# A change to a kernel

A Trainium2 kernel in raw Bass. Each change is traced through the code before it is run; then its result is given, and at the end why.

## The inputs

From the reference program:

~~~python
D_MODEL = 1024
BATCH = 1
SEQ = 512
DEPTH = 1
N_META = 16
CONV_WIDTH = 3
D_CONV = D_MODEL
CONV_GROUPS = 16
SB_HEAD_DIM = 64
SB_HEADS = 16
D_ATTN = SB_HEADS * SB_HEAD_DIM
N_BRANCH = 2
D_IN = 3 * D_CONV + 3 * D_ATTN + N_BRANCH * D_MODEL
D_FF = 2816
Q_BLOCK = 128
RMS_EPS = 1e-6
CHUNK = 64
SSM_WIDTH = 1024
SSM_GROUP = 16
SSM_GROUPS = SSM_WIDTH // SSM_GROUP
SSM_STATE = 64
DT_MIN = 1e-3
DT_MAX = 1e-1
MLA_HEADS = 16
QK_NOPE = 64
QK_ROPE = 32
V_HEAD = 64
Q_LORA = 256
KV_LORA = 256
MLA_WIDTH = MLA_HEADS * V_HEAD
ROPE_BASE = 10000.0
EPS = 1e-6
IN_SPLITS = (SSM_WIDTH, SSM_WIDTH, Q_LORA, KV_LORA, QK_ROPE, MLA_WIDTH, D_MODEL, D_MODEL)
IN_WIDTH = sum(IN_SPLITS)
_drawn_inputs = setup_inputs
def setup_inputs(seed=0):
    out = dict(first_inputs(seed))
    for name, value in second_inputs(seed + 1).items():
        if name != "x":
            out[name + "_2"] = value
    return out
def setup_inputs(seed=0):
    import zlib
    import numpy as np
    out = dict(_drawn_inputs(seed))
    spreads = {}
    factors = {'b_gate': 8.0,
     'b_ada_2': 6.686,
     'g_pre_2': 8.0,
     'ssm_log_dt_2': 34.12,
     'ssm_a_re_2': 64.0,
     'ssm_a_im_2': 24.296,
     'ssm_b_re_2': 36.664,
     'ssm_b_im_2': 37.4,
     'ssm_c_re_2': 35.4,
     'ssm_c_im_2': 37.784,
     'b_glu_2': 62.835,
     'g_q_norm_2': 8.0,
     'g_kv_norm_2': 8.0,
     'g_post_2': 50.31}
    for name, (base, spread) in spreads.items():
        noise = np.random.default_rng([zlib.crc32(name.encode()), seed]).standard_normal(out[name].shape)
        drawn = base * np.exp(spread * noise) if base else spread * noise
        out[name] = __import__('jax').numpy.asarray(drawn.astype(out[name].dtype))
    for name, factor in factors.items():
        out[name] = (out[name] * factor).astype(out[name].dtype)
    return out
~~~

## The kernel

This version passes the check below. Parts that the changes do not touch are left out, as marked.

~~~python
from contextlib import ExitStack
import concourse.bass as bass
from concourse import mybir
import numpy as np
F32 = mybir.dt.float32
F32R = mybir.dt.float32r
I32 = mybir.dt.int32
ALU = mybir.AluOpType
ACT = mybir.ActivationFunctionType
AX = mybir.AxisListType
P = 128
D = 1024
# ... lines 13 to 15 left out
L1 = META + SEQ
HALF = L1 // 2
# ... lines 18 to 59 left out
SCORE = 1440
DIAGONAL = [(0, P), (512 + 80, P), (1024, P), (1296, P), (1008, META)]
KPAD = 5 * P
# ... lines 63 to 65 left out
SUB = 8
# ... lines 67 to 102 left out
def as_lin(x):
    return x if isinstance(x, Lin) else Lin(x)
def val(x):
    return as_lin(x).value
# ... lines 107 to 129 left out
def halves(ap):
    return ap.rearrange("p (h t) -> p h t", h=2)
def build(nc, weights, cond, params, tokens, bmat, cmat, positions, out):
    ctx = ExitStack()
    with ctx:
        def sem(name):
            return ctx.enter_context(nc.semaphore(name))
        BASE = 16512
        def sb(name, shape, offset, dt=F32):
            return nc.alloc_sbuf_tensor_at(name, shape, dt, offset=BASE + offset)
        UNIT = DT * L1 * 4
        WH = sb("WH", [P, SPLIT, JOB], 0, F32R)
        WL = sb("WL", [P, SPLIT, JOB], 16384, F32R)
        WR = sb("WR", [P, RAW, JOB], 32768)
        U = [40960 + UNIT * k for k in range(9)]
        def act_tile(name, unit, dt=F32R):
            return sb(name, [P, DT * L1], U[unit], dt)
        XH, XL = act_tile("XH", 0), act_tile("XL", 1)
        YH, YL = act_tile("YH", 2), act_tile("YL", 3)
        OH, OL = act_tile("OH", 4), act_tile("OL", 5)
        MH, ML = act_tile("MH", 6), act_tile("ML", 7)
        H = act_tile("H", 2, F32)
        F = act_tile("F", 3, F32)
        FH = sb("FH", [P, FT * SEQ], U[3], F32R)
        FL = sb("FL", [P, FT * SEQ], U[3] + FT * SEQ * 4, F32R)
        F2 = sb("F2", [P, DT * SEQ], U[0])
        X0 = act_tile("X0", 2, F32)
        A0 = U[6]
        LH = sb("LH", [P, SCORE], A0, F32R)
        LL = sb("LL", [P, SCORE], A0 + 4 * SCORE, F32R)
# ... lines 160 to 173 stand in the diff
        VT = sb("VT", [P, L1], M1 + 2112)
        CV = sb("CV", [P, L1], M1 + 4224)
# ... lines 176 to 181 stand in the diff
        STAGE = sb("STAGE", [P, 2, P], M2 + 1024)
        NTRI = sb("NTRI", [P, P], M2 + 2048, F32R)
        NONE = sb("NONE", [P, P], M2 + 2560, F32R)
        CR = sb("CR", [P, 16], M2 + 3072)
        CHL = sb("CHL", [P, DT, 2], M2 + 3136, F32R)
        MST = sb("MST", [48, P], M2 + 1024)
        NP = params.shape[1]
        PRM = sb("PRM", [P, NP], M2 + 3360)
        M3 = -(-(M2 + 3360 + NP * 4) // 32) * 32
        MB = sb("MB", [P, 24], M3)
        GG = sb("GG", [P, 16], M3 + 96)
        MROW = sb("MROW", [P, 4 * P], M3 + 160)
        assert M3 + 160 + 2048 <= 212800
        V = [40960 + 16384 * k for k in range(9)]
        assert V[8] == 172032
        def tile2(name, unit, dt=F32R):
            return sb(name, [P, DT * S2], V[unit], dt)
        X2H, X2L = tile2("X2H", 0), tile2("X2L", 1)
        US = sb("US", [P, GROUPS, NC], V[2])
        SZS = tile2("SZS", 3, F32)
        YG = tile2("YG", 4, F32)
        OMH, OML = tile2("OMH", 0), tile2("OML", 1)
        OM = tile2("OM", 6, F32)
        SGM = tile2("SGM", 7, F32)
# ... lines 206 to 215 left out
        SA1 = sb("SA1", [P, L1], M1 + 4224)
# ... lines 217 to 237 left out
        place, at6 = places(V[6], M1)
# ... lines 239 to 247 left out
        PWI = place("PWI", [P, PAIRS, SUB + 1])
        RVR = place("RVR", [P, PAIRS, SUB])
        RVI = place("RVI", [P, PAIRS, SUB])
# ... lines 251 to 288 left out
        RO = place("RO", [P, S2])
# ... lines 290 to 305 left out
        J = [nc.alloc_psum_tensor(f"J{s}", [P, 1024], F32) for s in range(2)]
        Z = nc.alloc_psum_tensor("Z", [P, 1536], F32)
        ZT = nc.alloc_psum_tensor("ZT", [P, 512], F32)
        PTB = [Z[:, 1024:1536], ZT[:]]
        YP = Z[:, 1024:1536]
        JV = [halves(j[:])[:, :, 0:HALF] for j in J]
        JK = [halves(j[:])[:, :, 0:HALFK] for j in J]
        def sums(half):
            return halves(Z[:, 0:1024])[:, :, 0:half]
        g_pre, g_mix, g_pref, g_ffn, b_gate, cw_mix, cw_ffn = (PARAM[k] for k in (
            "g_pre_mix", "g_post_mix", "g_pre_ffn", "g_post_ffn", "b_gate", "conv_w_mix", "conv_w_ffn"))
        (a_bada, a_gpre2, a_gpost2, a_glat, a_bglu, a_are, a_aim, a_ldt, a_d, a_inv, a_sgn) = (PARAM[k] for k in (
            "b_ada", "g_pre_2", "g_post_2", "g_lat", "b_glu", "a_re", "a_im", "log_dt", "ssm_d", "inv_freq", "sign"))
        in_landed = sem("in_landed")
        x_landed = sem("x_landed")
        h_landed = sem("h_landed")
        w_landed = [sem(f"w_landed{s}") for s in range(RAW)]
        w_hi = sem("w_hi")
        w_lo = sem("w_lo")
        job_done = sem("job_done")
        read_out = [sem(f"read_out{s}") for s in range(2)]
        consts = sem("consts")
        const_r = sem("const_r")
        zeroed = sem("zeroed")
        zeroed_act = sem("zeroed_act")
        c_lo = sem("c_lo")
        sq_done = sem("sq_done")
        sq_summed = sem("sq_summed")
        r_step = sem("r_step")
        r_ready = sem("r_ready")
        xf_ready = sem("xf_ready")
        xh_ready = sem("xh_ready")
        xl_ready = sem("xl_ready")
# ... lines 339 to 344 stand in the diff
        lf_masked = sem("lf_masked")
        lf_hi = sem("lf_hi")
        lf_lo = sem("lf_lo")
        cum_done = sem("cum_done")
        a_exp = sem("a_exp")
        a_masked = sem("a_masked")
        a_hi = sem("a_hi")
        a_lo = sem("a_lo")
        pv_done = sem("pv_done")
        o_hi = sem("o_hi")
        vt_done = sem("vt_done")
        v_hi = sem("v_hi")
        conv_step = sem("conv_step")
        y_hi = sem("y_hi")
        y_lo = sem("y_lo")
        gate_step = sem("gate_step")
        mf_ready = sem("mf_ready")
        m_hi = sem("m_hi")
        m_lo = sem("m_lo")
        u_copied = sem("u_copied")
        fconv_step = sem("fconv_step")
        gelu_done = sem("gelu_done")
        f_hi = sem("f_hi")
        f_lo = sem("f_lo")
# ... lines 369 to 446 left out
        def _(sp):
# ... lines 448 to 507 left out
            def load_us(half):
                for k in range(2):
                    sp.wait_ge(u_stored[k], val(16 * (2 * half + 2)))
                g = slice(half * GROUPS // 2, (half + 1) * GROUPS // 2)
# ... lines 512 to 588 left out
        def _(pe):
            def job(n, t, xh, xl, ready=None, before=0, start=0, half=HALF):
# ... lines 591 to 595 left out
                for k in range(8):
                    w = slice(k * P, (k + 1) * P)
# ... lines 598 to 605 left out
            def real(n, t):
# ... lines 607 to 609 left out
                for k in range(8):
                    w = slice(k * P, (k + 1) * P)
# ... lines 612 to 631 left out
                pe.wait_ge(mod_landed, 16)
                pe.transpose(ZT[:, 0:48], MST[:], IDENT[0:48, 0:48]).then_inc(mod_turned, 1)
            def sum_squares(q, first, last, half=HALF):
                q = as_lin(q)
                pe.wait_ge(sq_done, val(q + 1))
                for h in range(2):
                    mm = pe.matmul(Z[:, 512 * h:512 * h + half], ONES[:],
                                   SQ[:, q % 2, h * half:(h + 1) * half], start=first, stop=last,
                                   skip_group_check=True)
                mm.then_inc(sq_summed, 1)
            def last_squares(q, half=HALF):
                for first, src, ready, count in ((True, SA1, sq_summed, q), (False, SQ[:, q % 2], sq_done, q + 1)):
                    pe.wait_ge(ready, val(count))
                    for h in range(2):
                        mm = pe.matmul(Z[:, 512 * h:512 * h + half], ONES[:], src[:, h * half:(h + 1) * half],
                                       start=first, stop=not first, skip_group_check=True)
                mm.then_inc(sq_summed, 1)
            pe.wait_ge(consts, 3)
            for m in range(DT):
                sum_squares(Q_PRE + m, m == 0, m == DT - 1)
            def scores(h):
                h = as_lin(h)
                r = slice(64 * (h % 2), 64 * (h % 2) + 64)
                if positive(h):
# ... lines 656 to 665 stand in the diff
                pe.wait_ge(lf_lo, val(h + 1))
                for kt, t0, w, c in PIECES:
                    for jt, u0, v, d in PIECES:
                        a, b = max(t0, u0, P * jt), min(t0 + w, u0 + v)
                        if jt < kt or a >= b:
                            continue
                        for ls in (LH, LL):
                            mm = pe.matmul(Z[:, c + a - t0:c + b - t0], (NTRI if jt == kt else NONE)[:],
                                           ls[:, d + a - u0:d + b - u0], start=False, stop=True,
                                           skip_group_check=True)
                mm.then_inc(cum_done, 1)
            def values(h, t):
                h, t = as_lin(h), as_lin(t)
                pe.wait_ge(read_out[slot(t)], nth(t))
                pe.wait_ge(a_lo, val(h + 1))
                o = J[t % 2]
                parts = [(kt, max(t0, P * kt, x), min(t0 + w, x + HALF), c - t0)
                         for x in (0, HALF) for kt, t0, w, c in PIECES
                         if max(t0, P * kt, x) < min(t0 + w, x + HALF)]
                seen = set()
                for kt, a, b, c in parts:
                    half = a // HALF
                    at = 512 * half - HALF * half
                    for vs, ps in ((VH, AH), (VH, AL), (VL, AH)):
                        mm = pe.matmul(o[:, at + a:at + b], vs[:, kt * P:(kt + 1) * P], ps[:, c + a:c + b],
                                       start=half not in seen, stop=True, skip_group_check=True)
                        seen.add(half)
                mm.then_inc(pv_done, 1)
            def turn_values(t):
                t = as_lin(t)
                pe.wait_ge(read_out[slot(t)], nth(t))
                for kt in range(5):
                    w = min(P, L1 - kt * P)
                    mm = pe.transpose(J[t % 2][0:w, P * kt:P * (kt + 1)], VT[:, kt * P:kt * P + w], IDENT[:])
# ... lines 700 to 706 stand in the diff
                job(n, t + 4, XH, XL)
                pe.wait_ge(read_out[slot(t + 1)], nth(t + 1) + 1)
                pe.wait_ge(read_out[slot(t + 2)], nth(t + 2) + 1)
                scores(h)
                if m.base or m.reg is not None:
                    values(h - 1, t + 5)
                job(n + 1, t + 6, XH, XL)
                turn_values(t + 7)
                ada(n + 2, 2 * P, True, False, m)
                ada(n + 3, 2 * P, False, True, m)
                job(n + 4, t + 8, XH, XL)
                accumulate(h)
                job(n + 5, t + 9, XH, XL)
                scores(h + 1)
                pe.wait_ge(read_out[slot(t + 7)], nth(t + 7) + 1)
                values(h, t + 10)
                if last:
                    job(n + 6, t + 11, XH, XL, start=LIVE, half=HALFK)
                    job(n + 7, t + 12, XH, XL, start=LIVE, half=HALFK)
                else:
                    job(n + 6, t + 11, XH, XL)
                    job(n + 7, t + 12, XH, XL)
                accumulate(h + 1)
            job(N_MIX, T_MIX + 1, XH, XL, xl_ready)
# ... lines 731 to 758 left out
            for m in range(DT):
                t = T_DOWN + m
                pe.wait_ge(read_out[slot(t)], nth(t))
                for k in range(FT):
                    b = FT * m + k
                    n, w = N_DOWN + b // 8, slice(b % 8 * P, (b % 8 + 1) * P)
# ... lines 765 to 780 left out
            def sum_squares2(q, first, last):
                q = as_lin(q)
                pe.wait_ge(sq_done, val(q + 1))
                pe.matmul(Z[:, 0:S2], ONES[:], SQ[:, q % 2, 0:S2], start=first, stop=last,
                          skip_group_check=True).then_inc(sq_summed, 1)
            def job2(n, t, xh, xl, ready=None, before=0):
# ... lines 787 to 790 left out
                for k in range(8):
                    w = slice(k * P, (k + 1) * P)
# ... lines 793 to 803 left out
            def half_rows(x):
                return slice(64 * x, 64 * x + 64)
            def states_in(m):
# ... lines 807 to 818 left out
                for g in range(GT):
                    pr, r = g // 2, half_rows(g % 2)
                    for x, (bb, cp) in enumerate(((BBR, CPR[m % 2]), (BBI, CPI[m % 2]))):
                        at = 512 * (g % 2) + P * (g // 2)
                        mm = pe.matmul(J[(t + 1) % 2][0:GP, at:at + P], bb[r, PT_ * m + pr],
                                       cp[r, pr, 0:SUB].rearrange("p i q -> p (i q)"),
                                       start=x == 0, stop=False, skip_group_check=True)
                    mm = pe.matmul(J[(t + 1) % 2][0:GP, at:at + GP], IDENT[r, r.start:r.start + GP], DD[r, GT * m + g],
                                   start=False, stop=True, skip_group_check=True)
# ... lines 828 to 830 left out
                for g in range(GT):
                    pr, r = g // 2, half_rows(g % 2)
                    for x in range(2):
                        at = 512 * (m % 2) + PT_ * NC * x + NC * pr
                        mm = pe.matmul(Z[r, at:at + NC], BT[:, x, P * pr + 64 * (g % 2):P * pr + 64 * (g % 2) + 64],
                                       US[:, GT * m + g], start=True, stop=True, skip_group_check=True)
                mm.then_inc(b_done, 1)
            def turn_y(m):
# ... lines 839 to 841 left out
                for i in range(SUB):
                    for x in range(2):
                        r = half_rows(x)
                        mm = pe.matmul(ZT[r, NC * i:NC * (i + 1)], YT[r, i].rearrange("p a q -> p (a q)"), IDENT[r, r],
                                       start=True, stop=True, skip_group_check=True)
                mm.then_inc(yt_turned, 1)
            for m in range(DT):
# ... lines 849 to 858 left out
                for a in range(PT_):
                    for g in (a, a + PT_):
                        pe.matmul(YP[half_rows(g // PT_), P * a:P * (a + 1)], US[:, GT * m + g], TK[m % 2][:, g],
                                  start=a == 0, stop=False, skip_group_check=True)
                pe.wait_ge(s_ready, val(m + 1))
                for odd in range(2):
                    for x, (cp, st) in enumerate(((CPR[m % 2], SR[m % 2]), (CPI[m % 2], SI[m % 2]))):
                        for g in (odd, PT_ + 1 - odd, odd + 2, PT_ + 3 - odd):
                            pr, r, at = g // 2, half_rows(g % 2), P * (g % PT_)
                            mm = pe.matmul(YP[half_rows(g // PT_), at:at + P], st[r, pr, 0:NC],
                                           cp[r, pr, 1:SUB + 1].rearrange("p i q -> p (i q)"),
                                           start=False, stop=x == 1, skip_group_check=True)
# ... lines 871 to 885 left out
            def attend(m):
                n, t, h = N_ATT + 4 * m, T_ATT + 8 * m, 2 * m
                s = n % SPLIT
                def gate(j, first, last):
# ... lines 890 to 894 left out
                    for k in range(first, last):
                        w = slice(k * P, (k + 1) * P)
# ... lines 897 to 901 left out
                def up(j, turn, xh, xl):
                    pe.wait_ge(read_out[slot(turn)], nth(turn))
                    for k in range(LATT):
                        w = slice((LATT * j + k) * P, (LATT * j + k + 1) * P)
# ... lines 906 to 918 left out
                def score(u):
# ... lines 920 to 922 left out
                    for a, (qs, ks) in enumerate(((Q2H, K2H), (Q2H, K2L), (Q2L, K2H))):
                        mm = pe.matmul(Z[:, 512 * (u % 2):512 * (u % 2) + P * (i + 1)], qs[x][:, P * i:P * (i + 1)],
                                       ks[x][:, 0:P * (i + 1)], start=a == 0, stop=a == 2, skip_group_check=True)
# ... lines 926 to 934 left out
                def values2(x):
# ... lines 936 to 938 left out
                    for j in range(4):
                        for a, (vs, ps) in enumerate(((V2H, PTH), (V2H, PTL), (V2L, PTH))):
                            mm = pe.matmul(J[(t + 6 + x) % 2][:, P * j:S2], vs[:, P * j:P * (j + 1)],
                                           ps[:, j, P * j:], start=(j == 0 and a == 0), stop=(j == 3 and a == 2),
                                           skip_group_check=True)
# ... lines 944 to 957 left out
                def z_m(first, last):
                    for k in range(first, last):
                        w = slice(k * P, (k + 1) * P)
# ... lines 961 to 992 left out
            repeat(pe, DT, 2, merge)
            for m in range(DT):
                job2(N_OUT2 + m, T_OUT2 + m, M2H, M2L, m2_lo if m == 0 else None)
            pe.wait_ge(sq_summed, Q_POST2 + DT - 1)
            pe.matmul(Z[:, 0:S2], ONES[:], SA2[:], start=True, stop=False, skip_group_check=True)
            sum_squares2(Q_POST2 + DT - 1, False, True)
        @block.scalar
        def _(act):
            def split_hi(n):
                n = as_lin(n)
                if n.base >= N_LAST:
                    return
                act.wait_ge(w_landed[n % RAW], val(16 * (n // RAW) + 16))
                if positive(n - SPLIT + 1):
                    act.wait_ge(job_done, val(n - SPLIT + 1))
                act.activation(WH[:, n % SPLIT, :], WR[:, n % RAW, :], ACT.Copy).then_inc(w_hi, 1)
            def square(q, src, half=HALF):
                q = as_lin(q)
                if positive(q - 1):
                    act.wait_ge(sq_summed, val(q - 1))
                act.activation(halves(SQ[:, q % 2, 0:2 * half]), src, ACT.Square).then_inc(sq_done, 1)
            def job_result(t, n):
                act.wait_ge(job_done, val(as_lin(n) + 1))
                return JV[as_lin(t) % 2]
# ... lines 1017 to 1023 stand in the diff
            for m in range(DT):
                if m % 2 == 0:
                    act.wait_ge(x_landed, 16 * (DT // 2))
                square(Q_PRE + m, halves(X0[:, m * L1:(m + 1) * L1]))
            for n in range(SPLIT - 2):
                split_hi(n)
            def root(e, width=L1):
                r = RB[:, e % 2, 0:width]
# ... lines 1032 to 1037 stand in the diff
            split_hi(SPLIT - 2)
            split_hi(SPLIT - 1)
            def q_hi(m, t, n):
                m = as_lin(m)
# ... lines 1042 to 1051 stand in the diff
            def softplus(h):
                h = as_lin(h)
                act.wait_ge(z_done, val(h + 1))
                if positive(h):
                    act.wait_ge(a_lo, val(h))
                act.activation(E[:], Z[:, 0:SCORE], ACT.Abs).then_inc(soft_step, 1)
                act.wait_ge(soft_step, val(3 * h + 1))
                act.activation(E[:], E[:], ACT.Exp, scale=-1.0).then_inc(soft_step, 1)
                act.wait_ge(soft_step, val(3 * h + 2))
                act.activation(E[:], E[:], ACT.Ln, bias=1.0).then_inc(soft_step, 1)
            def fail_hi(h):
                h = as_lin(h)
                act.wait_ge(lf_masked, val(len(DIAGONAL) * (h + 1)))
                if positive(h):
                    act.wait_ge(cum_done, val(h))
                act.activation(LH[:], E[:], ACT.Copy).then_inc(lf_hi, 1)
            def weight_exp(h):
                h = as_lin(h)
                act.wait_ge(cum_done, val(h + 1))
                act.wait_ge(lf_lo, val(h + 1))
                act.activation(E[:], Z[:, 0:SCORE], ACT.Exp).then_inc(a_exp, 1)
            def weight_hi(h):
                h = as_lin(h)
                act.wait_ge(a_masked, val(len(DIAGONAL) * (h + 1)))
# ... lines 1076 to 1078 left out
            def head_out(h, m, t):
                h = as_lin(h)
                r = slice(64 * (h % 2), 64 * (h % 2) + 64)
                act.wait_ge(pv_done, val(h + 1))
                act.activation(halves(OH[r, cols(m * L1, L1)]), JV[as_lin(t) % 2][r], ACT.Copy).then_inc(o_hi, 1)
            def mix(m, last=False):
# ... lines 1085 to 1094 left out
                act.activation(halves(VT[:]), src, ACT.Copy).then_inc(read_out[(t + 4) % 2], 1)
# ... lines 1096 to 1103 left out
                act.activation(halves(CT[:]), src, ACT.Copy).then_inc(read_out[(t + 6) % 2], 1)
# ... lines 1105 to 1127 left out
            def gates(m):
                n = N_GATE + 4 * m
                first = m.base == 0 and m.reg is None
                for j, g in enumerate((CT, CV)):
# ... lines 1132 to 1139 left out
                    act.activation(halves(g[:, 0:KEPT]), JK[as_lin(t) % 2], ACT.Sigmoid,
# ... lines 1141 to 1155 left out
            for m in range(DT):
# ... lines 1157 to 1160 left out
                act.activation(halves(F[:, m * L1 + LIVE:(m + 1) * L1]), JK[t % 2], ACT.Copy)
                square(Q_MIX + m, JK[t % 2], HALFK)
            def pre_norm_hi(q, e, count):
                for m in range(DT):
                    act.wait_ge(h_ready, val(count * DT + m + 1))
                    square(q + m, halves(H[:, m * L1 + LIVE:(m + 1) * L1]), HALFK)
# ... lines 1167 to 1173 left out
            def up(i):
# ... lines 1175 to 1179 left out
                act.activation(halves(PP[:, 0:KEPT]), JK[as_lin(t) % 2], ACT.Copy).then_inc(read_out[t % 2], 1)
# ... lines 1181 to 1189 left out
            for m in range(DT):
# ... lines 1191 to 1199 left out
                square(Q_FFN + m, halves(J[t % 2][:, 0:SEQ]), HALFS)
# ... lines 1201 to 1216 left out
            for m in range(DT):
# ... lines 1218 to 1229 left out
                if m == 2:
                    act.wait_ge(trig_in, 3)
                    act.activation(SM[6][:], SM[2][:], ACT.Sin).then_inc(trig_out, 1)
                    act.activation(SM[7][:], SM[2][:], ACT.Sin, scale=0.5).then_inc(trig_out, 1)
# ... lines 1234 to 1266 left out
            for k in range(4):
# ... lines 1268 to 1273 left out
                if k == 2:
                    act.wait_ge(trig_in, 4)
                    act.activation(TAB[:], TAB[:], ACT.Sin, scale=PRM[:, a_sgn:a_sgn + 1]).then_inc(trig_out, 1)
            act.wait_ge(pattern, 6)
            for x in range(2):
                act.activation(Q2H[x][96:P], PAT[96:P, 0], ACT.Copy)
                act.activation(Q2L[x][96:P], PAT[96:P, 0], ACT.Copy, scale=0.0)
                act.activation(K2H[x][96:P], PAT[96:P, 1], ACT.Copy, scale=MASKED)
                act.activation(K2L[x][96:P], PAT[96:P, 0], ACT.Copy, scale=0.0).then_inc(kr_hi, 1)
# ... lines 1283 to 1294 left out
            def attend(m):
# ... lines 1296 to 1311 left out
                def exponent(u):
# ... lines 1313 to 1316 left out
                    act.activation(PB[:, u % 2, 0:P * (i + 1)], Z[:, 512 * (u % 2):512 * (u % 2) + P * (i + 1)],
                                   ACT.Exp, scale=SCALE2, bias=NM[:, u:u + 1], accum_out=SU[:, u:u + 1])\
# ... lines 1319 to 1355 left out
            for m in range(DT):
                s = slice(m * S2, (m + 1) * S2)
# ... lines 1358 to 1397 left out
        def _(dve):
            def split_lo(n):
# ... lines 1400 to 1403 left out
                dve.tensor_tensor(WL[:, n % SPLIT, :], WR[:, n % RAW, :], WH[:, n % SPLIT, :].bitcast(F32),
                                  ALU.subtract).then_inc(w_lo, 1)
            def low(dst, src, hi):
                return dve.tensor_tensor(dst, src, hi.bitcast(F32), ALU.subtract)
# ... lines 1408 to 1412 left out
            low(CHL[:, :, 1], CR[:].rearrange("p (k x) -> p k x", x=2)[:, :, 1], CHL[:, :, 1]).then_inc(c_lo, 1)
            def root(e, last, half=HALF):
                dve.wait_ge(sq_summed, val(last))
                r = RB[:, e % 2, 0:2 * half]
                dve.tensor_scalar(halves(r), sums(half), 1.0 / D, EPS, ALU.mult, ALU.add).then_inc(r_step, 1)
                dve.wait_ge(r_step, val(2 * e + 1))
                dve.reciprocal(r, r).then_inc(r_step, 1)
                dve.wait_ge(r_ready, val(e + 1))
                return r
            def normed(src, g, e, r, count, start=0):
                def normed_lo(k):
                    s = slice(k * L1 + start, (k + 1) * L1)
                    dve.wait_ge(xh_ready, val(count * DT + k + 1))
                    low(XL[:, s], [CT, VT][k % 2][:, 0:L1 - start], XH[:, s]).then_inc(xl_ready, 1)
                for m in range(DT):
                    if m >= 2:
                        dve.wait_ge(xl_ready, val(count * DT + m - 1))
                    dve.scalar_tensor_tensor(out=[CT, VT][m % 2][:, 0:L1 - start], in0=src[:, m * L1 + start:(m + 1) * L1],
                                             scalar=PRM[:, g + m:g + m + 1],
                                             in1=r, op0=ALU.mult, op1=ALU.mult).then_inc(xf_ready, 1)
                    if m:
                        normed_lo(m - 1)
                normed_lo(DT - 1)
            for n in range(SPLIT - 2):
                split_lo(n)
            r = root(0, Q_PRE + DT)
            normed(X0, g_pre, 0, r, 0)
            split_lo(SPLIT - 2)
# ... lines 1441 to 1452 stand in the diff
            def softplus(h):
                h = as_lin(h)
                dve.wait_ge(soft_step, val(3 * h + 3))
                dve.scalar_tensor_tensor(out=E[:], in0=Z[:, 0:SCORE], scalar=0.0, in1=E[:],
                                         op0=ALU.max, op1=ALU.add).then_inc(sp_ready, 1)
            def fail_lo(h):
                h = as_lin(h)
                dve.wait_ge(lf_hi, val(h + 1))
                low(LL[:], E[:], LH[:]).then_inc(lf_lo, 1)
            def weight_lo(h):
                h = as_lin(h)
                dve.wait_ge(a_hi, val(h + 1))
                low(AL[:], E[:], AH[:]).then_inc(a_lo, 1)
            def head_out(h, m, t):
                h, t = as_lin(h), as_lin(t)
                r = slice(64 * (h % 2), 64 * (h % 2) + 64)
                dve.wait_ge(o_hi, val(h + 1))
                low(halves(OL[r, cols(m * L1, L1)]), JV[t % 2][r], halves(OH[r, cols(m * L1, L1)]))\
                    .then_inc(read_out[t % 2], 1)
            def mix(m, last=False):
                n, t, h = N_MIX + 2 + 8 * m, T_MIX + 10 * m, 2 * m
                later = m.base or m.reg is not None
                dve.nop().then_inc(read_out[(t + 3) % 2], 1)
                split_lo(n + 3)
# ... lines 1477 to 1487 left out
                low(VL[:, 0:4 * P], J[(t + 7) % 2][:, 0:4 * P], VH[:, 0:4 * P])
                low(VL[0:META, 4 * P:], J[(t + 7) % 2][0:META, 4 * P:5 * P], VH[0:META, 4 * P:])\
# ... lines 1490 to 1498 left out
                dve.tensor_tensor(halves(PP[:, 2:]), JV[(t + 8) % 2], halves(CT[:]), ALU.mult)\
# ... lines 1500 to 1507 left out
                dve.tensor_tensor(halves(CT[:]), JV[(t + 9) % 2], halves(CV[:]), ALU.mult)\
# ... lines 1509 to 1512 left out
                low(YL[:, cols(m * L1, L1)], CT[:], YH[:, cols(m * L1, L1)]).then_inc(y_lo, 1)
# ... lines 1514 to 1519 left out
            def taps(m, w, tiles, step, width=L1, first=2):
                cv = CV[:, 0:width]
                for k in range(3):
                    tap = PRM[:, cols(w + (2 - k) * tiles + m, 1)]
                    src = PP[:, first - k:first - k + width]
                    if k == 0:
                        dve.tensor_scalar(cv, src, tap, None, ALU.mult).then_inc(step, 1)
                    else:
                        dve.scalar_tensor_tensor(out=cv, in0=src, scalar=tap, in1=cv,
                                                 op0=ALU.mult, op1=ALU.add).then_inc(step, 1)
# ... lines 1530 to 1532 left out
            def gates(m):
# ... lines 1534 to 1546 left out
                dve.tensor_tensor(halves(VT[:, 0:KEPT]), JK[tc % 2], halves(CT[:, 0:KEPT]), ALU.mult)\
# ... lines 1548 to 1555 left out
                dve.tensor_tensor(halves(PP[:, 2:2 + KEPT]), JK[td % 2], halves(CV[:, 0:KEPT]), ALU.mult)\
# ... lines 1557 to 1559 left out
                dve.tensor_tensor(PP[:, 2:2 + KEPT], PP[:, 2:2 + KEPT], VT[:, 0:KEPT], ALU.add).then_inc(mf_ready, 1)
                dve.wait_ge(m_hi, val(m + 1))
                low(ML[:, cols(m * L1 + LIVE, KEPT)], PP[:, 2:2 + KEPT], MH[:, cols(m * L1 + LIVE, KEPT)]).then_inc(m_lo, 1)
# ... lines 1563 to 1574 left out
            def add_normed(f, stride, g, r, count, start):
                for m in range(DT):
                    s = slice(m * L1 + start, (m + 1) * L1)
# ... lines 1578 to 1580 left out
                    dve.scalar_tensor_tensor(out=tmp, in0=f[:, (m + 1) * stride - (L1 - start):(m + 1) * stride],
                                             scalar=PRM[:, g + m:g + m + 1], in1=r,
                                             op0=ALU.mult, op1=ALU.mult).then_inc(t_ready, 1)
                    dve.wait_ge(t_ready, val(count * DT + m + 1))
                    dve.tensor_tensor(H[:, s], H[:, s], tmp, ALU.add).then_inc(h_ready, 1)
# ... lines 1586 to 1591 left out
            def up(i):
# ... lines 1593 to 1603 left out
                dve.tensor_tensor(CT[:, 0:SEQ], J[(t + 1) % 2][:, 0:SEQ], VT[:, 0:SEQ], ALU.mult)\
                   .then_inc(read_out[(t + 1) % 2], 1)
                dve.wait_ge(f_hi, val(i + 1))
                low(FL[:, cols(i * SEQ, SEQ)], CT[:, 0:SEQ], FH[:, cols(i * SEQ, SEQ)]).then_inc(f_lo, 1)
# ... lines 1608 to 1618 left out
            def link(ins):
                steps[0] += 1
                ins.then_inc(setup, 1)
                dve.wait_ge(setup, steps[0])
            def mul(o, x, y):
                link(dve.tensor_tensor(o, x, y, ALU.mult))
            def add(o, x, y, op=ALU.add):
                link(dve.tensor_tensor(o, x, y, op))
            def cmul(o_r, o_i, a_r, a_i, b_r, b_i, t1, t2):
                mul(t1, a_r, b_r)
                mul(t2, a_i, b_i)
                add(o_r, t1, t2, ALU.subtract)
                mul(t1, a_r, b_i)
                mul(t2, a_i, b_r)
                add(o_i, t1, t2)
            def reduce_angle(x, n):
                link(dve.tensor_scalar(n, x, float(1 / (2 * np.pi)), MAGIC, ALU.mult, ALU.add))
                link(dve.tensor_scalar(n, n, MAGIC, None, ALU.subtract))
                for part in (TURN1, TURN2, TURN3):
                    link(dve.scalar_tensor_tensor(out=x, in0=n, scalar=-part, in1=x, op0=ALU.mult, op1=ALU.add))
# ... lines 1639 to 1641 left out
            link(dve.tensor_tensor(MB[:], ZT[:, 0:24], PRM[:, a_bada:a_bada + 24], ALU.add))
            link(dve.tensor_tensor(MB[:], MB[:], ZT[:, 24:48], ALU.add))
            link(dve.scalar_tensor_tensor(out=GG[:, 0:8], in0=MB[:, 8:16], scalar=1.0, in1=PRM[:, a_gpre2:a_gpre2 + 8],
                                          op0=ALU.add, op1=ALU.mult))
            link(dve.tensor_tensor(GG[:, 8:16], MB[:, 16:24], PRM[:, a_gpost2:a_gpost2 + 8], ALU.mult))
            def root2(e, last, count):
                dve.wait_ge(sq_summed, val(last))
                r = RB[:, e % 2, 0:S2]
                dve.tensor_scalar(r, Z[:, 0:S2], 1.0 / count, EPS, ALU.mult, ALU.add).then_inc(r_step, 1)
# ... lines 1651 to 1656 left out
            def low2(m):
                dve.wait_ge(xh_ready, val(2 * DT + m + 1))
                s = slice(m * S2, (m + 1) * S2)
                dve.scalar_tensor_tensor(out=X2L[:, s], in0=[CT, VT][m % 2][:, 0:S2], scalar=MB[:, m:m + 1],
                                         in1=X2H[:, s].bitcast(F32), op0=ALU.add, op1=ALU.subtract).then_inc(xl_ready, 1)
            for m in range(DT):
                if m >= 2:
                    dve.wait_ge(xl_ready, val(2 * DT + m - 1))
                dve.scalar_tensor_tensor(out=[CT, VT][m % 2][:, 0:S2], in0=H[:, m * L1 + META:(m + 1) * L1],
                                         scalar=GG[:, m:m + 1], in1=r, op0=ALU.mult, op1=ALU.mult).then_inc(xf_ready, 1)
# ... lines 1667 to 1680 left out
            for m in range(DT):
# ... lines 1682 to 1685 left out
                if m == 2:
                    dve.wait_ge(trig_out, 4)
                    mul(cs, sh, sh)
                    link(dve.tensor_scalar(cs, cs, -2.0, 1.0, ALU.mult, ALU.add))
# ... lines 1690 to 1696 left out
                    add(den, t1, t2)
                    link(dve.reciprocal(den, den))
                    link(dve.tensor_scalar(nr, ar, 1.0, None, ALU.subtract))
                    mul(t1, nr, are)
                    mul(t2, ai, aim)
                    add(fr, t1, t2)
# ... lines 1703 to 1705 left out
                    add(fi, t1, t2, ALU.subtract)
                    mul(fi, fi, den)
                if m == 3:
# ... lines 1709 to 1712 left out
                    link(dve.tensor_scalar(NCI[:], CM[:, 1], -1.0, None, ALU.mult))
                if m == 4:
# ... lines 1715 to 1724 left out
                    for j in range(SUB):
                        dve.tensor_copy(RVR[:, :, j], PWR[:, :, SUB - 1 - j])
                        ins = dve.tensor_copy(RVI[:, :, j], PWI[:, :, SUB - 1 - j])
                    ins.then_inc(pow_ready, 1)
# ... lines 1729 to 1731 left out
            for x in range(2):
                r, w = slice(64 * x, 64 * x + 64), [64, GROUPS, GP]
                dve.tensor_tensor(DD[r], IDENT[r, 64 * x:64 * x + GP].unsqueeze(1).to_broadcast(w),
                                  PRM[r, a_d:a_d + GROUPS].unsqueeze(2).to_broadcast(w),
                                  ALU.mult).then_inc(dd_ready, 1)
# ... lines 1737 to 1753 left out
            def states(m):
                ps = slice(PT_ * m, PT_ * (m + 1))
# ... lines 1756 to 1763 left out
                br, bi = (Z[:, 512 * (m % 2) + PT_ * NC * x:512 * (m % 2) + PT_ * NC * (x + 1)]
# ... lines 1765 to 1767 left out
                add(VR[:], V1[:], V2[:])
                mul(V1[:], bi, wc)
                mul(V2[:], br, ws)
                add(VI[:], V1[:], V2[:], ALU.subtract)
                flat = [x[:].rearrange("p a c -> p (a c)") for x in (MT, VR, VI, V1, V2)]
                link(dve.tensor_tensor_scan(flat[3], flat[0], flat[1], 0.0, ALU.mult, ALU.add))
                link(dve.tensor_tensor_scan(flat[4], flat[0], flat[2], 0.0, ALU.mult, ALU.add))
# ... lines 1775 to 1778 left out
                add(SR[m % 2][:, :, 1:], VR[:], VI[:], ALU.subtract)
                mul(VR[:], V1[:], ws)
                mul(VI[:], V2[:], wc)
                dve.tensor_tensor(SI[m % 2][:, :, 1:], VR[:], VI[:], ALU.add).then_inc(s_ready, 1)
# ... lines 1783 to 1789 left out
            for k in range(4):
# ... lines 1791 to 1793 left out
                if k == 1:
                    dve.wait_ge(pos_landed, 16)
                    link(dve.tensor_copy(TAB[:], POSI[:]))
                    link(dve.tensor_scalar(TAB[:], TAB[:], PRM[:, a_inv:a_inv + 1], None, ALU.mult))
                    reduce_angle(TAB[:], R2[:])
                    dve.nop().then_inc(trig_in, 1)
            def low_lat(k):
                dve.wait_ge(xh_ready, val(3 * DT + k + 1))
                s = slice(k % LATT * S2, (k % LATT + 1) * S2)
                low((LQL, LKL)[k // LATT][:, s], [CT, VT][k % 2][:, 0:S2], (LQH, LKH)[k // LATT][:, s]).then_inc(xl_ready, 1)
            def latent(first, r):
                for k in range(first, first + LATT):
                    if k >= 2:
                        dve.wait_ge(xl_ready, val(3 * DT + k - 1))
                    dve.scalar_tensor_tensor(out=[CT, VT][k % 2][:, 0:S2], in0=LATF[:, k * S2:(k + 1) * S2],
                                             scalar=PRM[:, a_glat + k:a_glat + k + 1], in1=r,
                                             op0=ALU.mult, op1=ALU.mult).then_inc(xf_ready, 1)
                for k in range(first, first + LATT):
                    low_lat(k)
            def rope(src):
                dve.tensor_tensor(RO[0:64], src[64:P], TAB[64:P], ALU.mult)
                return dve.tensor_tensor(R2[0:64], src[0:64], TAB[0:64], ALU.mult)
# ... lines 1816 to 1818 left out
            link(dve.tensor_scalar(TAB[0:64], R2[0:64], -2.0, 1.0, ALU.mult, ALU.add))
# ... lines 1820 to 1822 left out
            dve.tensor_tensor(RO[0:64], RO[0:64], R2[0:64], ALU.add).then_inc(rope_ready, 1)
# ... lines 1824 to 1826 left out
            for x in range(2):
                ins = low(K2L[x][64:96], RO[0:32], K2H[x][64:96])
            ins.then_inc(kr_ready, 1)
            dve.wait_ge(kr_ready, 1)
            def attend(m):
# ... lines 1832 to 1838 left out
                dve.tensor_tensor(RO[0:64], RO[0:64], R2[0:64], ALU.add).then_inc(rope_ready, 1)
                dve.wait_ge(rope_hi, val(h + 4))
                for x in range(2):
                    ins = low(Q2L[x][64:96], RO[32 * x:32 * x + 32], Q2H[x][64:96])
                ins.then_inc(q_ready, 1)
                dve.wait_ge(q_top, val(h + 2))
                for x in range(2):
                    ins = low(Q2L[x][0:64], J[(t + 1) % 2][64 * x:64 * x + 64, 0:S2], Q2H[x][0:64])
                ins.then_inc(read_out[(t + 1) % 2], 1)
                dve.wait_ge(k_hi, val(m + 1))
                for x in range(2):
                    ins = low(K2L[x][0:64], J[t % 2][64 * x:64 * x + 64, 0:S2], K2H[x][0:64])
                ins.then_inc(read_out[t % 2], 1)
                split_lo(n + 3)
                dve.wait_ge(q_ready, val(m + 1))
                def peak(u):
                    g, i = 8 * m + u, u % 4
                    dve.wait_ge(s_done, val(g + 1))
                    dve.reduce_max(MX[:, u:u + 1], Z[:, 512 * (u % 2):512 * (u % 2) + P * (i + 1)], AX.X)\
                       .then_inc(mx_ready, 1)
                    dve.wait_ge(mx_ready, val(g + 1))
                    dve.tensor_scalar(NM[:, u:u + 1], MX[:, u:u + 1], -SCALE2, None, ALU.mult).then_inc(nm_ready, 1)
                def normalise(u):
# ... lines 1862 to 1866 left out
                    dve.tensor_scalar(p, p, RC[:, u:u + 1], None, ALU.mult).then_inc(pn_ready, 1)
                def weights_lo(u):
                    g, i = 8 * m + u, u % 4
                    dve.wait_ge(pt_hi, val(g + 1))
                    low(PTL[:, 0:i + 1, P * i:P * (i + 1)],
                        PTB[u % 2][:, 0:P * (i + 1)].rearrange("p (j s) -> p j s", s=P),
                        PTH[:, 0:i + 1, P * i:P * (i + 1)]).then_inc(pt_lo, 1)
                def gated(x):
                    r = slice(64 * x, 64 * x + 64)
                    dve.wait_ge(pv2_done, val(h + x + 1))
                    dve.wait_ge(read_out[slot(t + 5)], nth(t + 5) + 1)
                    dve.tensor_tensor(OM[r, cols(m * S2, S2)], J[(t + 6 + x) % 2][r, 0:S2], VZ[r], ALU.mult)\
# ... lines 1879 to 1886 left out
                low(V2L[:], J[(t + 4) % 2][:, 0:S2], V2H[:]).then_inc(read_out[(t + 4) % 2], 1)
# ... lines 1888 to 1900 left out
            for m in range(DT):
                s = slice(m * S2, (m + 1) * S2)
                dve.wait_ge(yg_hi, val(m + 1))
                low(YGL[:, s], YG[:, s], YGH[:, s]).then_inc(yg_lo, 1)
            def glu(m):
# ... lines 1906 to 1912 left out
                dve.scalar_tensor_tensor(out=G1[:], in0=J[(t + 1) % 2][:, 0:S2], scalar=PRM[:, cols(a_bglu + m, 1)],
                                         in1=G2[:], op0=ALU.add, op1=ALU.mult).then_inc(glu_step, 1)
                dve.wait_ge(glu_step, val(2 * m + 1))
                dve.nop().then_inc(read_out[(t + 1) % 2], 1)
                dve.tensor_tensor(G1[:], G1[:], SZS[:, cols(m * S2, S2)], ALU.mult).then_inc(glu_step, 1)
                dve.wait_ge(ys_hi, val(m + 1))
                low(YSL[:, cols(m * S2, S2)], G1[:], YSH[:, cols(m * S2, S2)]).then_inc(ys_lo, 1)
                dve.wait_ge(om_hi, val(m + 1))
                low(OML[:, cols(m * S2, S2)], OM[:, cols(m * S2, S2)], OMH[:, cols(m * S2, S2)]).then_inc(om_lo, 1)
            repeat(dve, DT, 2, glu)
            def merge(m):
# ... lines 1924 to 1929 left out
                dve.tensor_tensor(G3[:], J[t % 2][:, 0:S2], G2[:], ALU.mult).then_inc(read_out[t % 2], 1)
# ... lines 1931 to 1934 left out
                dve.tensor_tensor(G4[:], J[(t + 1) % 2][:, 0:S2], G1[:], ALU.mult).then_inc(read_out[(t + 1) % 2], 1)
                dve.wait_ge(read_out[slot(t + 1)], nth(t + 1) + 1)
                dve.wait_ge(read_out[slot(t)], nth(t) + 1)
                dve.tensor_tensor(G4[:], G4[:], G3[:], ALU.add).then_inc(m2_ready, 1)
                dve.wait_ge(m2_hi, val(m + 1))
                low(M2L[:, cols(m * S2, S2)], G4[:], M2H[:, cols(m * S2, S2)]).then_inc(m2_lo, 1)
# ... lines 1941 to 1947 left out
            for m in range(DT):
                s = slice(m * S2, (m + 1) * S2)
                link(dve.scalar_tensor_tensor(out=F3[:, s], in0=F3[:, s], scalar=GG[:, 8 + m:9 + m], in1=r,
                                              op0=ALU.mult, op1=ALU.mult))
                dve.tensor_tensor(F3[:, s], F3[:, s], RES[:, s], ALU.add).then_inc(fin, 1)
        @block.gpsimd
        def _(pool):
            pool.memset(STAGE[:], 1.0).then_inc(zeroed_pool, 1)
# ... lines 1956 to 1958 left out
            pool.affine_select(out=STAGE[:, 0, :], in_=STAGE[:, 0, :], compare_op=ALU.is_ge, fill=0.0,
# ... lines 1960 to 1975 left out
            def gather_squares(q, total, width):
                for m in range(1, DT - 1):
# ... lines 1978 to 1980 left out
                    pool.tensor_tensor(total[:, 0:width], SQ[:, q % 2, 0:width] if m == 1 else total[:, 0:width],
                                       SQ[:, (q + m) % 2, 0:width], ALU.add).then_inc(sq_summed, 2 if m == 1 else 1)
# ... lines 1983 to 1985 left out
            def link(ins):
                steps[0] += 1
                ins.then_inc(pool_step, 1)
                pool.wait_ge(pool_step, steps[0])
            def tt(o, x, y, op=ALU.mult):
# ... lines 1991 to 1997 left out
            def turned(o_r, o_i, a_r, a_i, b_r, b_i, t1, t2):
                link(tt(t1, a_r, b_r))
                link(tt(t2, a_i, b_i))
                link(tt(o_r, t1, t2, ALU.subtract))
                link(tt(t1, a_r, b_i))
                link(tt(t2, a_i, b_r))
                link(tt(o_i, t1, t2, ALU.add))
# ... lines 2005 to 2022 left out
            for m in range(DT):
                ps = slice(PT_ * m, PT_ * (m + 1))
# ... lines 2025 to 2032 left out
                link(tt(BPR[:], k1, k2, ALU.subtract))
                link(tt(k1, bbr, ri))
                link(tt(k2, bbi, rr))
                tt(BPI[:], k1, k2, ALU.add).then_inc(bp_ready, 1)
# ... lines 2037 to 2044 left out
                link(tt(CPR[m % 2][:], K1[:], K2[:], ALU.add))
                link(tt(K1[:], nci, pr))
                link(tt(K2[:], cr, pi))
                tt(CPI[m % 2][:], K1[:], K2[:], ALU.subtract).then_inc(cp_ready, 1)
# ... lines 2049 to 2148 left out
~~~

## The check

Each version is built for the chip and then run in the instruction-level simulator with its race detector on. The run must end, and the outputs must be finite and agree with the reference within bounds. A version can fail by a data race, a semaphore race, a deadlock, NaN or inf, wrong values, a read of memory that it has not written, or a refusal by the build. The simulator fills memory that was never written with NaN and refuses most reads of bytes that still belong to an earlier tile.

## Change 1, to the kernel above

~~~diff
--- before.py
+++ after.py
@@ -160,14 +160,13 @@
         AH = sb("AH", [P, SCORE], A0 + 8 * SCORE, F32R)
         AL = sb("AL", [P, SCORE], A0 + 12 * SCORE, F32R)
         A1 = A0 + 16 * SCORE
-        QH = sb("QH", [P, L1], A1, F32R)
-        QL = sb("QL", [P, L1], A1 + 2112, F32R)
+        QS = [sb("QS0", [P, L1], A1, F32R), sb("QS1", [P, L1], A1 + 2112, F32R)]
         VH = sb("VH", [P, 5 * P], A1 + 4224, F32R)
         VL = sb("VL", [P, 5 * P], A1 + 6784, F32R)
         assert A1 + 9344 <= U[8]
         M0 = U[8]
         E = sb("E", [P, SCORE], M0)
-        KH = sb("KH", [P, KPAD], M0 + 4 * SCORE, F32R)
+        KS0 = sb("KS0", [P, KPAD], M0 + 4 * SCORE, F32R)
         KL = sb("KL", [P, KPAD], M0 + 4 * SCORE + 2560, F32R)
         M1 = M0 + 4 * SCORE + 5120
         CT = sb("CT", [P, L1], M1)
@@ -176,6 +175,7 @@
         PP = sb("PP", [P, L1 + 2], M1 + 6336)
         RB = sb("RB", [P, 2, L1], M1 + 8480)
         SQ = sb("SQ", [P, 2, L1], M1 + 12704)
+        KS = [KS0, sb("KS1", [P, KPAD], M1 + 12704, F32R)]
         M2 = M1 + 16928
         IDENT = sb("IDENT", [P, P], M2)
         ONES = sb("ONES", [P, P], M2 + 512)
@@ -339,6 +339,7 @@
         t_ready = sem("t_ready")
         h_ready = sem("h_ready")
         qk_hi = sem("qk_hi")
+        k_both = sem("k_both")
         z_done = sem("z_done")
         soft_step = sem("soft_step")
         sp_ready = sem("sp_ready")
@@ -656,10 +657,12 @@
                     pe.wait_ge(a_exp, val(h))
                 banks = set()
                 for kt, t0, w, c in PIECES:
-                    for ks, qs in ((KH, QH), (KH, QL), (KL, QH)):
-                        mm = pe.matmul(Z[:, c:c + w], ks[r, kt * P:(kt + 1) * P], qs[r, t0:t0 + w],
-                                       start=c // 512 not in banks, stop=True, skip_group_check=True)
-                        banks.add(c // 512)
+                    k = slice(kt * P, (kt + 1) * P)
+                    mm = pe.matmul(Z[:, c:c + w], KS[h % 2][:, k], QS[h % 2][:, t0:t0 + w],
+                                   start=c // 512 not in banks, stop=True, skip_group_check=True)
+                    banks.add(c // 512)
+                    mm = pe.matmul(Z[:, c:c + w], KL[r, k], QS[h % 2][r, t0:t0 + w],
+                                   start=False, stop=True, skip_group_check=True)
                 mm.then_inc(z_done, 1)
             def accumulate(h):
                 h = as_lin(h)
@@ -700,7 +703,7 @@
                 mm.then_inc(vt_done, 1)
             pe.wait_ge(c_lo, 1)
             pe.wait_ge(const_r, 2)
-            pe.wait_ge(zeroed_act, 2)
+            pe.wait_ge(zeroed_act, 3)
             pe.wait_ge(zeroed, 2)
             def mix(m, last=False):
                 n, t, h = N_MIX + 2 + 8 * m, T_MIX + 10 * m, 2 * m
@@ -1017,7 +1020,7 @@
             act.wait_ge(consts, 3)
             act.activation(NTRI[:], STAGE[:, 0, :], ACT.Copy, scale=-1.0).then_inc(const_r, 1)
             act.activation(NONE[:], STAGE[:, 1, :], ACT.Copy, scale=-1.0).then_inc(const_r, 1)
-            act.activation(KH[:, L1:], STAGE[:, 1, 0:KPAD - L1], ACT.Copy, scale=0.0).then_inc(zeroed_act, 1)
+            act.activation(KS0[:, L1:], STAGE[:, 1, 0:KPAD - L1], ACT.Copy, scale=0.0).then_inc(zeroed_act, 1)
             act.activation(KL[:, L1:], STAGE[:, 1, 0:KPAD - L1], ACT.Copy, scale=0.0).then_inc(zeroed_act, 1)
             act.wait_ge(in_landed, 32)
             act.activation(CHL[:].rearrange("p k x -> p (k x)"), CR[:], ACT.Copy).then_inc(w_hi, 1)
@@ -1032,6 +1035,7 @@
                 act.wait_ge(r_step, val(2 * e + 2))
                 act.activation(r, r, ACT.Sqrt).then_inc(r_ready, 1)
             root(0)
+            act.activation(KS[1][:, L1:], STAGE[:, 1, 0:KPAD - L1], ACT.Copy, scale=0.0).then_inc(zeroed_act, 1)
             for m in range(DT):
                 act.wait_ge(xf_ready, val(m + 1))
                 act.activation(XH[:, m * L1:(m + 1) * L1], [CT, VT][m % 2][:], ACT.Copy).then_inc(xh_ready, 1)
@@ -1042,10 +1046,14 @@
                 src = job_result(t, n)
                 if positive(2 * m):
                     act.wait_ge(z_done, val(2 * m))
-                act.activation(halves(QH[:]), src, ACT.Copy, scale=0.125).then_inc(qk_hi, 1)
+                act.activation(halves(QS[0][0:64]), src[0:64], ACT.Copy, scale=0.125)
+                act.activation(halves(QS[1][64:P]), src[64:P], ACT.Copy, scale=0.125).then_inc(qk_hi, 1)
             def k_hi_(t, n):
                 src = job_result(t, n)
-                act.activation(halves(KH[:, 0:L1]), src, ACT.Copy).then_inc(qk_hi, 1)
+                act.activation(halves(KS[0][0:64, 0:L1]), src[0:64], ACT.Copy)
+                act.activation(halves(KS[1][64:P, 0:L1]), src[64:P], ACT.Copy).then_inc(qk_hi, 1)
+                act.activation(halves(KS[0][64:P, 0:L1]), src[0:64], ACT.Copy)
+                act.activation(halves(KS[1][0:64, 0:L1]), src[64:P], ACT.Copy).then_inc(k_both, 1)
             q_hi(0, T_MIX + 1, N_MIX)
             split_hi(SPLIT)
             k_hi_(T_MIX + 2, N_MIX + 1)
@@ -1441,12 +1449,17 @@
             split_lo(SPLIT - 1)
             def q_lo(m, t):
                 dve.wait_ge(qk_hi, val(2 * m + 1))
-                dve.scalar_tensor_tensor(out=halves(QL[:]), in0=JV[as_lin(t) % 2], scalar=0.125,
-                                         in1=halves(QH[:]).bitcast(F32),
-                                         op0=ALU.mult, op1=ALU.subtract).then_inc(read_out[as_lin(t) % 2], 1)
+                for x in range(2):
+                    r, other = slice(64 * x, 64 * x + 64), slice(64 - 64 * x, P - 64 * x)
+                    ins = dve.scalar_tensor_tensor(out=halves(QS[x][other]), in0=JV[as_lin(t) % 2][r], scalar=0.125,
+                                                   in1=halves(QS[x][r]).bitcast(F32), op0=ALU.mult, op1=ALU.subtract)
+                ins.then_inc(read_out[as_lin(t) % 2], 1)
             def k_lo(m, t):
                 dve.wait_ge(qk_hi, val(2 * m + 2))
-                low(halves(KL[:, 0:L1]), JV[as_lin(t) % 2], halves(KH[:, 0:L1])).then_inc(read_out[as_lin(t) % 2], 1)
+                low(halves(KL[0:64, 0:L1]), JV[as_lin(t) % 2][0:64], halves(KS[0][0:64, 0:L1]))
+                dve.wait_ge(k_both, val(m + 1))
+                low(halves(KL[64:P, 0:L1]), JV[as_lin(t) % 2][64:P], halves(KS[1][64:P, 0:L1]))\
+                    .then_inc(read_out[as_lin(t) % 2], 1)
             q_lo(0, T_MIX + 1)
             split_lo(SPLIT)
             k_lo(0, T_MIX + 2)
~~~

### Trace

1. The hunks in order.
 - SBUF: `QH`/`QL` become `QS[0]`/`QS[1]` at the same addresses and shape. `KH` becomes `KS0` at the same place.
 - `KS1` is a new name at `M1 + 12704`, the address of `SQ`.
 - Semaphore `k_both` is added.
 - `scores` issues two matmuls per piece instead of three.
 - PE waits for `zeroed_act` 3 instead of 2.
 - ACT: the pad zeroing is renamed, and a third zeroing, for `KS[1]`, follows `root(0)`.
 - `q_hi` becomes two copies and `k_hi_` becomes four copies.
 - DVE: `q_lo` and `k_lo` each become two instructions over partition halves.

2. Space of `KS1`. L1 = 16 + 512 = 528 and KPAD = 640. `SQ` takes 2·528·4 = 4224 bytes per partition and `KS1` takes 2560, so it ends before `M2 = M1 + 16928`. It covers all of `SQ[:, 0]` and the first 112 columns of `SQ[:, 1]`. Total space does not grow.

3. Is `SQ` still being read when the pad of `KS1` is zeroed? ACT's `root` waits for `act.wait_ge(r_step, val(2 * e + 2))`. DVE raises `r_step` in its `root` only after `dve.wait_ge(sq_summed, val(last))` with last = Q_PRE + DT. In the first norm, PE's `sum_squares` increments `sq_summed` after each of its DT pairs, so all reads of `SQ` have completed. The zeroing comes after `root(0)` on ACT, and the data copies of `k_hi_` come later still. That closes the start of the overlay.

4. Does `SQ` come back while `KS1` is live? The next printed writer is `square(Q_MIX + m, ...)`, after the `mix` and `gates` work on ACT. Before it, ACT's `head_out` has waited for `pv_done` of the last head. PE increments that in `values`, which waits for `a_lo` and hence for the chain from that head's scores. Every read of `KS1` is over by then. No printed line inside `mix` uses `SQ`; some lines of `mix` are left out.

5. The algebra of `scores`. For h = 0, `QS[0][0:64]` holds Q hi of head 0 from `src[0:64]`. `q_lo` with x = 0 has r = 0:64 and other = 64:128, so `QS[0][64:128]` holds Q lo of head 0. `KS[0]` holds K hi of head 0 in rows 0:64, and again in rows 64:128 by `halves(KS[0][64:P, 0:L1]), src[0:64]`. The 128-row product is therefore Kh·Qh + Kh·Ql, and `KL[r]` against `QS[0][r]` adds Kl·Qh. For h = 1, r = 64:128 and other = slice(0, 64): hi sits in 64:128, lo in 0:64, and `KS[1]` carries K hi of head 1 in both halves. These are the three terms of the old code. The values close.

6. Padding and accumulation. At kt = 4 the slice is 512:640, so columns 528:640 must have been written too. All 128 rows are zeroed in `KS0`, `KL` and `KS[1]`, with three increments against `pe.wait_ge(zeroed_act, 3)`. The start flag goes with the first matmul into each bank, and the `KL` product has start False over the same columns. The full-row matmul uses all row groups, so it shares rows with the 64-row `KL` product beside it. The Trainium skill's PSUM page warns of writes from different row tiles of one tiling mode into one bank and quadrant; a 128-row matmul and a 64-row one are not of one tiling mode.

7. Overwrites in the next trip. For the next pair, `q_hi` waits for `z_done` 2m before writing `QS`. `k_hi_` follows it on ACT. DVE's lo writes follow through `qk_hi`. At m = 1 the value 2 means that heads 0 and 1 have been scored; at m = 7 it is 14. Each hi copy without an increment stands before an incrementing one on the same FIFO engine. Reads of an older trip are covered.

8. Counts. `q_hi` and `k_hi_` still add one to `qk_hi` each, so 2m+1 and 2m+2 hold. `k_both` gains one per `k_hi_`, and `k_lo` waits for m+1: 1 at m = 0, 4 at m = 3, 8 at m = 7. ACT does not wait for DVE between its second and fourth copy, so no cycle arises. Only `k_hi_` increments `k_both` in print.

9. Does PE see complete K tiles? It waits for `read_out` of t+1 and t+2 before `scores(h)`. The increment for K hangs on DVE's second `low`, issued after `dve.wait_ge(k_both, val(m + 1))`. All four ACT copies are therefore finished before PE reads, and before the J slot is reused.

10. Who touches the J bank in `k_hi_` and `k_lo`? The second ACT copy raises `qk_hi`. DVE, waiting for `qk_hi` 2m+2, then issues `low(halves(KL[0:64, 0:L1]), JV[as_lin(t) % 2][0:64], ...)`, reading partitions 0:64 of J in both banks. ACT goes straight on to its third copy, into `KS[0][64:P, 0:L1]`, which reads `src[0:64]`: the same tile, the same two banks, quadrants 0 and 1. Does a line order the two? The `k_both` wait stands after this `low`, and ACT waits for nothing between its copies. At m = 0 the two reads become ready on the same event, the completion of the second copy. The same holds at every m. Nothing orders them.

11. Does read against read matter? The Trainium skill's PSUM page says that ScalarE and VectorE reads of one bank and quadrant at once raise a collision and return wrong data, reads against reads included. The old code had one ACT read of the K result, and `qk_hi` ordered it before the DVE read. The new third copy lies outside that order. The DVE instruction for 64:P waits for `k_both`, so only the 0:64 pair is exposed.

12. Legality of the other operands. `q_lo` has one PSUM and one SBUF input on the same start partition, with output on the other half; `K2L[x][0:64]` from `J[64 * x...]` already moves halves so. `k_lo` stays in its own half.

13. Weighing. Values, padding, counts and the overlay hold. The one fault is the pair of unordered reads of a J bank by ACT's third K copy and DVE's first `low`, present on every trip. The remaining doubt is whether the detector counts two reads as a bank conflict. The forecast is a PSUM bank conflict, reported as a race at the first K split.

Verdict before the run: it fails with a data race (chance of passing: 37 in 100).

### Result

The version failed with a data race.

~~~text
PsumBankConflict: PSUM bank conflict (core 0): DVE READ(J0) and the earlier Activation READ(J0) both use PSUM bank 0, partitions 0-31, and nothing orders them: the earlier instruction is Activation instruction #33 and engine DVE is only synchronized with Activation instructions through #32.
Prior Instruction I-7351 : ACT Activation out=[dt.float32r@KS0_75_set+40960:[[640, 64], [1, 528]]] in=[dt.float32@J0_set:[[1024, 64], [512, 2], [1, 264]], 0, 1, 0] func=ActivationFunctionType.Copy 
Current Instruction I-9095 : DVE TensorTensor wait:S[qk_hi]>=2 out=[dt.float32r@KL_76_set:[[640, 64], [1, 528]]] in=[dt.float32@J0_set:[[1024, 64], [512, 2], [1, 264]], dt.float32@KS0_75_set:[[640, 64], [1, 528]]] op=AluOpType.subtract 
~~~

## Trying a fix

Step 10 found this. Activation #33 (I-7351, `KS0` at +40960, 64 rows of 640) is the third copy; I-9095, holding only `qk_hi` 2, is DVE's first `low`. Synchronization through #32 is the second copy. The `k_both` wait belongs before both lows.

~~~diff
--- before.py
+++ after.py
@@ -1457,6 +1457,6 @@
             def k_lo(m, t):
                 dve.wait_ge(qk_hi, val(2 * m + 2))
+                dve.wait_ge(k_both, val(m + 1))
                 low(halves(KL[0:64, 0:L1]), JV[as_lin(t) % 2][0:64], halves(KS[0][0:64, 0:L1]))
-                dve.wait_ge(k_both, val(m + 1))
                 low(halves(KL[64:P, 0:L1]), JV[as_lin(t) % 2][64:P], halves(KS[1][64:P, 0:L1]))\
                     .then_inc(read_out[as_lin(t) % 2], 1)
~~~

The fourth K copy raises `k_both` after all four ACT reads of the J tile, so both DVE reads now follow them. ACT needs nothing from `k_lo` before that increment, so no cycle forms. Counts and space stay as they were, and `q_lo` already waits for both Q copies. The remaining risk is a second fault behind the first, most likely an access to `SQ` or `KS1` in the left-out lines of `mix`. Chance of passing: 85 in 100.

The patched version passed the check.

The run confirms that one moved line closes the reported conflict, and that no second fault stood behind it in the simulator; the patched version was not run on a chip. The patch cures the fault. DVE's first `low` now also follows the fourth copy, which reads the other 64 partitions, so that overlap is given up. An increment on the third copy, waited for before this `low`, would keep it.

## Why change 1 failed

The Trainium skill's PSUM page decides the case: two engines may not use one bank and quadrant at once, reads against reads included. Before the change `qk_hi` hung on the one ACT read of the K result, so ACT was finished with the tile when DVE began. On a chip the error and wrong values are to be expected whenever the two reads overlap. This kernel on a chip: not run.

The trace in hindsight. The forecast before the change's run was right, by the right cause, and step 10 decided it. Step 13's doubt, whether two reads count as a conflict, is settled by the message.

Step 4 rested partly on left-out lines of `mix`. Step 6 set the row-tile warning aside by inference, since the 128-row matmul and the 64-row one are not of one tiling mode. The patched version keeps both the overlay and that matmul pair; the simulator accepted them, and for the chip the pair is not run.

To carry over. When an ACT hand-off copy is split into several reads of one PSUM tile, check for each DVE read that it is ordered against each of the copies that read a bank and quadrant it reads too, for example by a wait for an increment on the last such copy or on a later ACT copy, or by an ACT wait for the DVE read before the later such copies, since reads by two engines in one bank and quadrant also conflict; copies that read only other quadrants need no such order for their PSUM reads.
